# A change to a kernel

A Trainium2 kernel in raw Bass. Each change is traced through the code before it is run; then its result is given, and at the end why.

## The inputs

From the reference program:

~~~python
D_MODEL = 1024
BATCH = 1
SEQ = 256
DEPTH = 2
DEC_BATCH = 1
DEC_SEQ = 512
PAST_LEN = 128
N_MIXERS = 2
D_FF = 2816
FFN_RESIDUAL_WEIGHT = 0.5
CONV_WIDTH = 31
CONV_HALF = CONV_WIDTH // 2
N_HEADS = 8
QK_NOPE_DIM = 128
QK_ROPE_DIM = 64
V_HEAD_DIM = 128
Q_LORA_RANK = 384
KV_LORA_RANK = 256
ROPE_THETA = 10000.0
Q_BLOCK = 128
NORM_EPS = 1e-6
kernel_name = 'hybrid_conformer_mla_encoder'
_drawn_inputs = setup_inputs
def setup_inputs(seed: int = 0) -> dict:
    key = jax.random.key(seed)
    ks = iter(jax.random.split(key, 64))
    def w(shape, fan_in):
        return jax.random.normal(next(ks), shape, jnp.float32) * fan_in ** -0.5
    def g(n):
        return 1.0 + 0.01 * jax.random.normal(next(ks), (n,), jnp.float32)
    def b(n):
        return 0.01 * jax.random.normal(next(ks), (n,), jnp.float32)
    p = {}
    p['x_prompt'] = jax.random.normal(next(ks), (BATCH, SEQ, D_MODEL), jnp.float32)
    p['x_sample'] = jax.random.normal(next(ks), (DEC_BATCH, DEC_SEQ, D_MODEL), jnp.float32)
    def add_ffn(prefix):
        p[prefix + '_pre_g'] = g(D_MODEL)
        p[prefix + '_w_gate'] = w((D_MODEL, D_FF), D_MODEL)
        p[prefix + '_w_up'] = w((D_MODEL, D_FF), D_MODEL)
        p[prefix + '_w_down'] = w((D_FF, D_MODEL), D_FF)
        p[prefix + '_post_g'] = g(D_MODEL)
    add_ffn('l0_ffn1')
    p['l0_mix_pre_g'] = g(D_MODEL)
    p['l0_conv_w_pw1'] = w((D_MODEL, 2 * D_MODEL), D_MODEL)
    p['l0_conv_b_pw1'] = b(2 * D_MODEL)
    p['l0_conv_w_dw'] = w((CONV_WIDTH, D_MODEL), CONV_WIDTH)
    p['l0_conv_b_dw'] = b(D_MODEL)
    p['l0_conv_ln_g'] = g(D_MODEL)
    p['l0_conv_ln_b'] = b(D_MODEL)
    p['l0_conv_w_pw2'] = w((D_MODEL, D_MODEL), D_MODEL)
    p['l0_conv_b_pw2'] = b(D_MODEL)
    p['l0_mix_post_g'] = g(D_MODEL)
    add_ffn('l0_ffn2')
    add_ffn('l1_ffn1')
    p['l1_mix_pre_g'] = g(D_MODEL)
    p['l1_mla_w_dq'] = w((D_MODEL, Q_LORA_RANK), D_MODEL)
    p['l1_mla_q_norm_g'] = g(Q_LORA_RANK)
    p['l1_mla_w_uq'] = w((Q_LORA_RANK, N_HEADS * (QK_NOPE_DIM + QK_ROPE_DIM)), Q_LORA_RANK)
    p['l1_mla_w_dkv'] = w((D_MODEL, KV_LORA_RANK + QK_ROPE_DIM), D_MODEL)
    p['l1_mla_kv_norm_g'] = g(KV_LORA_RANK)
    p['l1_mla_w_uk'] = w((KV_LORA_RANK, N_HEADS * QK_NOPE_DIM), KV_LORA_RANK)
    p['l1_mla_w_uv'] = w((KV_LORA_RANK, N_HEADS * V_HEAD_DIM), KV_LORA_RANK)
    p['l1_mla_w_o'] = w((N_HEADS * V_HEAD_DIM, D_MODEL), N_HEADS * V_HEAD_DIM)
    p['l1_mix_post_g'] = g(D_MODEL)
    add_ffn('l1_ffn2')
    return p
def setup_inputs(seed=0):
    import zlib
    import numpy as np
    out = dict(_drawn_inputs(seed))
    spreads = {}
    factors = {'l0_ffn1_pre_g': 7.749,
     'l0_ffn1_post_g': 8.0,
     'l0_mix_pre_g': 7.321,
     'l0_conv_b_pw1': 4.33,
     'l0_conv_ln_g': 5.233,
     'l0_conv_ln_b': 4.063,
     'l0_mix_post_g': 7.168,
     'l0_ffn2_pre_g': 8.0,
     'l0_ffn2_post_g': 8.0,
     'l1_ffn1_pre_g': 8.0,
     'l1_ffn1_post_g': 8.0,
     'l1_mix_pre_g': 8.0,
     'l1_mla_q_norm_g': 8.0,
     'l1_mla_kv_norm_g': 8.0,
     'l1_mix_post_g': 64.0,
     'l1_ffn2_pre_g': 64.0,
     'l1_ffn2_post_g': 64.0,
     'l0_conv_b_dw': 4.219,
     'l0_conv_b_pw2': 3.575}
    for name, (base, spread) in spreads.items():
        noise = np.random.default_rng([zlib.crc32(name.encode()), seed]).standard_normal(out[name].shape)
        drawn = base * np.exp(spread * noise) if base else spread * noise
        out[name] = __import__('jax').numpy.asarray(drawn.astype(out[name].dtype))
    for name, factor in factors.items():
        out[name] = (out[name] * factor).astype(out[name].dtype)
    return out
~~~

## The kernel

This version passes the check below. Parts that the changes do not touch are left out, as marked.

~~~python
from contextlib import ExitStack
from itertools import count
import concourse.bass as bass
from concourse import mybir
F32 = mybir.dt.float32
F32R = mybir.dt.float32r
I32 = mybir.dt.int32
ALU = mybir.AluOpType
ACT = mybir.ActivationFunctionType
AX_X = mybir.AxisListType.X
P = 128
D_MODEL = 1024
KT = D_MODEL // P
D_FF = 2816
PROMPT, SAMPLE = 256, 512
TOK = PROMPT + SAMPLE
TILES = TOK // P
HALF = TOK // 2
WIDE = 512
EPS = 1e-6
SUBS = ("ffn", "conv", "ffn", "ffn", "mla", "ffn")
# ... lines 22 to 27 stand in the diff
TAPS = 31
CHAINED_CHUNKS, SPREAD_CHUNKS = (0, 1, 2, 4, 6), (3, 5, 7)
# ... lines 30 to 33 left out
PRODUCTS = [sum(POOL_TAPS[:c]) for c in range(CHAINS + 1)]
# ... lines 35 to 41 left out
PHASES = 4
GROUP = P // PHASES
# ... lines 44 to 46 left out
OUT_N = FAR + SAMPLE // PHASES
# ... lines 48 to 52 left out
NOPE, ROPE, VDIM = 128, 64, 128
Q_RANK, KV_RANK = 384, 256
QT, KVT = Q_RANK // P, KV_RANK // P
LAT = QT + KVT + 1
KV_COLS = KV_RANK + ROPE
# ... lines 58 to 67 left out
def factor(b):
    return 0.5 if SUBS[b] == "ffn" else 1.0
RING = 8
MLA_SLOTS = (0, 1, 2, 3, 4, 5, 6, 7, 0, 1, 2, 3, 0, 1, 2, 3, 0, 1, 2, 4, 5, 6, 7)
# ... lines 72 to 81 stand in the diff
                UNIT[name] = len(SLOT)
                SLOT.append(slots[i])
                LOADED.append(i < loaded)
            free[turn % 2] = [slots[i] for i in after]
            return turn + 1
# ... lines 87 to 92 left out
        else:
            for c0, n in FFN_BLOCKS:
                for c in range(c0, c0 + n, 2):
                    if c < PLAIN:
                        turn = group([("column", b, c + k, g) for k in range(2) for g in range(2)])
                    else:
# ... lines 99 to 104 stand in the diff
UNITS = len(SLOT)
LOADS = [sum(SLOT[i] == SLOT[u] and LOADED[i] for i in range(u + 1)) for u in range(UNITS)]
# ... lines 107 to 113 stand in the diff
    return UNIT0[b] + 2 * c if SUBS[b] == "conv" else UNIT["column", b, c, 0]
def row_unit(b, c, h=0):
    if SUBS[b] == "ffn":
        return UNIT["row", b, c // 2 * 2, h]
    return UNIT0[b] + (2 * KT if SUBS[b] == "conv" else 15) + c
# ... lines 119 to 123 left out
VECS = _col
PRE_ROW, POST_ROW, PW2_ROW, Q_ROW, KV_ROW, ROWS = 0, 6, 12, 13, 14, 15
# ... lines 126 to 131 stand in the diff
SUMS_BEHIND = {2: (0,), 3: (1, 2), 4: (3, 4, 5), 5: (6, 7, 8), 6: (9, 10, 11), 9: (12,), 12: (13,), 15: (14,), 18: (15,)}
SUMS_READY = {i: SUM_STEPS.index((i, "p")) + 1 for i in range(1, 5)}
# ... lines 134 to 142 left out
class Plan:
    def __init__(self):
# ... lines 145 to 151 stand in the diff
        self.clock = 0.0
        self.free_at = {}
# ... lines 154 to 158 left out
    def add(self, us, *step):
        self.steps.append(step)
        self.clock += us
    def free(self, unit, *event):
        self.freed[unit] = event
        self.free_at[unit] = self.clock
    def weights(self, ahead=7.0, until=None):
        while self.task < len(TASKS):
            kind, u = TASKS[self.task]
            if until is not None and u > until:
                break
# ... lines 170 to 184 stand in the diff
    s = Plan()
    def up(b, c, half, middle=()):
        q = s.q[b, c, half]
        s.weights(until=column_unit(b, c) + 1)
# ... lines 189 to 197 left out
        for c, half in order:
            s.q[b, c, half] = len(s.q)
    def down(b, n, t, h, j):
        c0, nc = blocks(b)[n]
        d = len(s.d)
        s.d[b, n, t, h] = d
        ffn, last = SUBS[b] == "ffn", n == len(blocks(b)) - 1
        s.weights(until=row_unit(b, c0 + nc - 1, h))
# ... lines 206 to 209 left out
        elif t == TILES - 1 and h == 1:
            for c in range(c0, c0 + nc):
                s.free(row_unit(b, c), "out", d + 1)
        s.weights()
# ... lines 214 to 219 stand in the diff
            for k, last in ((0, 2), (2, 4), (3, 5), (1, 6)):
                if i == last:
                    s.free(u + k, "pair", 7 * m + i + 1)
# ... lines 223 to 228 stand in the diff
        if not more:
            for t in range(TILES + 1):
# ... lines 231 to 346 left out
        splits(until=row_unit(b, 5))
# ... lines 348 to 351 left out
        for i, (c, half) in enumerate(order):
# ... lines 353 to 370 left out
    for b, kind in enumerate(SUBS):
# ... lines 372 to 383 left out
        if kind == "ffn":
            first = [(c, half) for half in range(2) for c in range(PLAIN)]
            number_ups(b, first)
            opening(b, first)
            for n, (c0, nc) in enumerate(FFN_BLOCKS):
# ... lines 389 to 395 stand in the diff
                            for k in SUMS_BEHIND.get(8 + TILES * h + t, ()) if n == 0 else ():
                                s.add(0, "block_sum", b, k)
            last_down(b)
        elif kind == "conv":
            first = [(c, half) for half in range(2) for c in range(2)]
# ... lines 401 to 511 left out
def trunk(nc, x_in, weights, vectors, rows, rope_in, spread_in, bias_in, ident_in, y_out, x_kept):
    work = plan()
    with ExitStack() as ctx:
        place, spot = [(nc.sbuf_base + 31) // 32 * 32], {}
# ... lines 516 to 522 left out
        def over(name, shape, offset, dt=F32):
            return nc.alloc_sbuf_tensor_at(name, shape, dt, offset=offset)
        def sem(name):
            return ctx.enter_context(nc.semaphore(name))
# ... lines 527 to 529 left out
        hid = sbuf("hid", [P, 2, 4, TOK], F32R)
        w_hi = sbuf("w_hi", [P, RING, D_MODEL], F32R)
        w_stage = sbuf("w_stage", [P, RING, D_MODEL])
        w_lo = over("w_lo", [P, RING, D_MODEL], spot["w_stage"], F32R)
        g_pre = sbuf("g_pre", [P, D_MODEL])
        g_post = sbuf("g_post", [P, D_MODEL])
# ... lines 536 to 539 left out
        rope = sbuf("rope", [P, TILES, 2, ROPE])
        stat = sbuf("stat", [P, 2, TILES, 8])
        pair = sbuf("pair", [P, 2, 6, 2])
# ... lines 543 to 547 left out
        sums = {1: over("sum1", [P, 2, 4, HALF], spare, F32R), 2: over("sum2", [P, 2, 4, HALF], spot["x"], F32R),
                3: over("sum3", [P, 2, 4, HALF], spot["x"] + block_bytes, F32R), 4: xn[:, :, 0:4, 0:HALF]}
        raw_sums = {i: over(f"raw_sum{i}", [P, 2, 4, HALF], at) for i, at in (
            (1, spare), (2, spot["x"]), (3, spot["x"] + block_bytes))}
        raw_sums[4] = over("raw_sum4", [P, 2, KT, TOK], spot["xn"])[:, :, 0:4, 0:HALF]
        first_p, r_sum, u_sum = (over(n, [P, HALF], spare + block_bytes + i * HALF * 4)
# ... lines 554 to 559 stand in the diff
        co = over("co", [P, KT, TOK], spot["hid"])
        pacc = over("pacc", [P, 2, CONV_OUT], spare)
# ... lines 562 to 588 left out
        ps = ctx.enter_context(nc.psum_tensor("ps", [P, 8, WIDE], F32))
        x_loaded = [sem(f"x_loaded{t}") for t in range(TILES)]
        vec_loaded, ident_loaded, rope_loaded = sem("vec_loaded"), sem("ident_loaded"), sem("rope_loaded")
        pre_loaded, post_loaded, lat_g_loaded = sem("pre_loaded"), sem("post_loaded"), sem("lat_g_loaded")
        w_loaded = [sem(f"w_loaded{s}") for s in range(RING)]
        w_rounded, w_split = sem("w_rounded"), sem("w_split")
        up_full, act_done, prod_done, h_hi, up_done = (
            sem(n) for n in ("up_full", "act_done", "prod_done", "h_hi", "up_done"))
        out_full, y_done, y_sq, y_gain, x_done, x_sq = (
            sem(n) for n in ("out_full", "y_done", "y_sq", "y_gain", "x_done", "x_sq"))
        xn_ready, turn_full, turn_hi, turn_done = (
            sem(n) for n in ("xn_ready", "turn_full", "turn_hi", "turn_done"))
        newton = sem("newton")
# ... lines 602 to 607 stand in the diff
        spread_loaded = [sem(f"spread_loaded{g}") for g in range(GROUPS)]
        sent = [sem(f"sent{g}") for g in range(GROUPS)]
        brought = [sem(f"brought{c}") for c in SPREAD_CHUNKS]
        ln_full, ln_stat, ln_xh, ln_back, ln_act, ln_hi, ln_done = (
            sem(n) for n in ("ln_full", "ln_stat", "ln_xh", "ln_back", "ln_act", "ln_hi", "ln_done"))
# ... lines 613 to 623 left out
        def cols(half):
            return slice(half * HALF, (half + 1) * HALF)
        def toks(t):
            return slice(t * P, (t + 1) * P)
        def half_row(h):
            return slice(h * WIDE, (h + 1) * WIDE)
# ... lines 630 to 640 left out
        def sum_parts(b, i, part):
# ... lines 642 to 651 left out
            if part == "s":
                return lo, lo, hi, ALU.add
# ... lines 654 to 659 stand in the diff
            return c - max(s for s, _ in FFN_BLOCKS if s <= c)
        def wait_free(engine, u):
            if before(u) is None:
                return
            what, n = work.freed[before(u)]
            if what == "up":
                engine.wait_ge(up_full, n)
            elif what == "out":
                engine.wait_ge(out_full, n)
            elif what == "pair":
                engine.wait_ge(pair_full, n)
            elif what == "latent":
# ... lines 672 to 677 stand in the diff
            return xn[rows_, i, h + 1, cols_] if h + 1 < HEADS else qr7[i][rows_, cols_]
        def keys_of(h, i):
# ... lines 680 to 703 left out
        def quarter(j):
            return slice(j * GROUP, (j + 1) * GROUP)
# ... lines 706 to 711 left out
        block = ctx.enter_context(nc.Block())
        @block.sync
        def _(sp):
            def row(to, n, loaded):
                sp.dma_start(to, rows[n:n + 1, :].broadcast_to([P, D_MODEL])).then_inc(loaded, 16)
# ... lines 717 to 756 left out
            load_x(5)
# ... lines 758 to 781 stand in the diff
                if u == UNIT0[2]:
                    sp.wait_ge(y_done, work.out_start[1] + 2 * TILES)
# ... lines 784 to 789 stand in the diff
                                 ).then_inc(lat_g_loaded, 16)
                wait_free(sp, u)
# ... lines 792 to 824 left out
        def _(pool):
            done = [0, 0]
            for kind, *at in work.steps:
# ... lines 828 to 831 left out
                if kind == "rope_q" and at[0] < 4:
# ... lines 833 to 835 left out
                    for h in (2 * at[0], 2 * at[0] + 1):
                        other = own_rows(h + 1)
                        for i in range(2):
                            if h + i > 0:
                                pool.wait_ge(blanks, 2 * h + i)
                            pool.wait_ge(w_split, done[0])
                            pool.memset(qr(h, i, other, slice(0, TOK)).bitcast(F32), 0.0).then_inc(blanks, 1)
                elif kind == "split":
                    u, = at
# ... lines 845 to 852 stand in the diff
                                       ALU.subtract).then_inc(w_split, 1)
                elif kind == "sums":
# ... lines 855 to 889 left out
                elif kind == "back":
                    t, = at
                    for i in range(2):
                        k = slice(4 * i, 4 * i + 4)
                        pool.wait_ge(ln_hi, 2 * t + i + 1)
                        pool.tensor_tensor(xn[:, 1, k, toks(t)], zs[:, t % 2, k, :], xn[:, 0, k, toks(t)].bitcast(F32),
# ... lines 896 to 905 stand in the diff
                    pe.matmul(ps[:, bank, 0:n], by[:, 0:P], by[:, 0:n], start=True, stop=True)
            def both(t, k, c):
                return [t[:, i, k, c] for i in range(2)]
            def unit(u, c0, n):
                return [t[:, SLOT[u], c0:c0 + n] for t in (w_hi, w_lo)]
            def flat(s0, s1, c0, n):
                return [t[:, s0:s1, :].rearrange("p a n -> p (a n)")[:, c0:c0 + n] for t in (w_hi, w_lo)]
# ... lines 913 to 919 stand in the diff
                            pe.wait_ge(y_done, work.out_end[b - 1] - 4 + 2 * r)
# ... lines 921 to 933 left out
            def winograd(b, c, g, i, m):
# ... lines 935 to 948 stand in the diff
                    mm = mm3(ps[:, PAIR_BANKS[g][i % 3], 0:HALF], unit(u + unit_, column * WIDE + k * P, P),
                             [input_block(a, j, k) for j in range(2)], k == 0, k == 3)
                mm.then_inc(pair_full, 1)
            def down(b, n, t, h, j, d):
                c0, nc_ = blocks(b)[n]
# ... lines 954 to 962 stand in the diff
                    pass
                elif SUBS[b] == "conv":
                    pe.wait_ge(ln_done, 2 * t + n + 1)
                else:
                    pe.wait_ge(o_done, 3 * (c0 + nc_ - 1) + t // 2 + 1)
# ... lines 968 to 970 left out
                elif j < 2:
                    pe.wait_ge(y_done, d - 1)
                elif 4 <= j < 8:
                    pe.wait_ge(y_done, d - 3)
                elif j >= 10:
# ... lines 976 to 992 stand in the diff
                pe.wait_ge(xn_ready, no + 1)
                for i in range(2):
                    if t in (2, 4) and b > 0:
                        pe.wait_ge(y_done, work.out_end[b - 1] - (2 if t == 2 else 0))
# ... lines 997 to 1041 left out
            def back(t):
                base = LN_BANKS[t % 3]
                for i in range(2):
                    pe.wait_ge(ln_xh, 2 * t + i + 1)
                    for k in range(4 * i, 4 * i + 4):
                        mm = pe.transpose(ps[:, base + i, k % 4 * P:(k % 4 + 1) * P],
                                          xh[:, t % 2, k * P:(k + 1) * P], ident[:, :])
                    mm.then_inc(ln_back, 1)
                if t == 0:
# ... lines 1051 to 1057 stand in the diff
                    pe.wait_ge(lat_done, i - 3)
                n = Q_RANK if which == "q" else KV_COLS
                for k in range(KT):
                    w = flat(0, 3, k * n, n) if which == "q" else flat(4, 8, k * n, n)
                    mm = mm3(ps[:, i % 4, 0:n], both(xn, k, toks(t)), w, k == 0, k == KT - 1)
                mm.then_inc(lat_full, 1)
            def lat_turn(which, t):
# ... lines 1065 to 1067 left out
                else:
                    last = {3: ("q", 5), 4: ("kv", 2), 5: ("kv", 3)}.get(t, (which, t - 1)) if which == "kv" else (which, t - 1)
                    pe.wait_ge(lat_turned, work.lat_turn[last] + 1)
                bank, c0 = lat_bank(which, t), 0 if which == "q" else Q_RANK
                for k in range(3):
                    src = key_tok[t] if c0 + k * P == Q_RANK + KV_RANK else lat_tok[:, t, c0 + k * P:c0 + (k + 1) * P]
                    mm = pe.transpose(ps[:, bank, k * P:(k + 1) * P], src, ident[:, :])
# ... lines 1075 to 1081 stand in the diff
                    pe.wait_ge(rq_done, t - 1)
                for k in range(QT):
                    mm = mm3(ps[:, t % 2, :], both(lat, k, toks(t)), flat(4, 8, KT * KV_COLS + k * WIDE, WIDE),
                             k == 0, k == QT - 1)
                mm.then_inc(rq_full, 1)
# ... lines 1087 to 1095 left out
            def proj(h, i):
# ... lines 1097 to 1099 left out
                if no < 2:
                    pe.wait_ge(lat_done, 11 + no)
                    pe.wait_ge(lat_turned, work.lat_turn["q", 3 * no + 2] + 1)
                else:
                    pe.wait_ge(proj_done, no - 1)
# ... lines 1105 to 1117 stand in the diff
                else:
                    u = UNIT0[4] + KV_UNIT[p]
                    for t in range(4) if i == 4 else range(4, 6):
                        for k in range(KVT):
                            mm = mm3(ps[:, bank, t % 4 * P:(t % 4 + 1) * P], both(lat, QT + k, toks(t)),
# ... lines 1123 to 1164 left out
            for kind, *at in work.steps:
# ... lines 1166 to 1168 left out
                    up_middle(*at)
                elif kind == "pair":
# ... lines 1171 to 1176 stand in the diff
                    taps(*at)
# ... lines 1178 to 1196 left out
                    value(*at)
# ... lines 1198 to 1205 stand in the diff
                act.activation(w_hi[:, s, 0:n], w_stage[:, s, 0:n], ACT.Copy).then_inc(w_rounded, 1)
            def up(b, c, half, part, q):
# ... lines 1208 to 1223 left out
            def winograd(b, c, g, i, m):
# ... lines 1225 to 1230 left out
                elif i in (2, 4, 5, 6):
                    o = (2, 4, 5, 6).index(i)
                    _, n, chunk, half = PAIR_OUT[o]
                    if g == 0:
                        act.wait_ge(pair_sum, 7 * m + n)
# ... lines 1236 to 1243 stand in the diff
                    act.wait_ge(sum_step, 16 * FFNS.index(b) + n + 1)
                    act.activation(sums[i][:, 0], raw_sums[i][:, 1], ACT.Copy).then_inc(sum_hi, 1)
            def spill(b, t):
                act.wait_ge(xn_ready, norm_no(b, t) + 1)
                act.dma_start(x_kept[toks(t), :], x[:, t, :]).then_inc(spilled, 16)
# ... lines 1249 to 1360 left out
            for kind, *at in work.steps:
# ... lines 1362 to 1364 left out
                if kind == "split":
                    split(*at)
                elif kind == "up":
# ... lines 1368 to 1373 stand in the diff
                    spill(*at)
# ... lines 1375 to 1409 left out
        def _(dve):
# ... lines 1411 to 1469 left out
            def winograd(b, c, g, i, m):
# ... lines 1471 to 1475 left out
                def out_of(o):
                    return bank(PAIR_OUT[o][0]) if g else gates[o]
                def times_gate(o):
# ... lines 1479 to 1490 stand in the diff
                    low(2)
# ... lines 1492 to 1514 left out
                elif i == 6:
                    dve.wait_ge(pair_sum, 7 * m + 4)
# ... lines 1517 to 1522 stand in the diff
                if (i, part) == (4, "h"):
                    dve.wait_ge(up_full, work.q[b, PLAIN - 1, 0] + 1)
# ... lines 1525 to 1776 left out
            for kind, *at in work.steps:
# ... lines 1778 to 1780 left out
                if kind == "lat_norm" and not waited[1]:
                    dve.wait_ge(rope_loaded, 16)
# ... lines 1783 to 1785 left out
                elif kind == "pair":
# ... lines 1787 to 1792 stand in the diff
                    post(*at)
# ... lines 1794 to 1835 left out
def kernel(**inputs):
# ... lines 1837 to 1846 left out
    def put(t):
        nonlocal u
        t = t.reshape(P, -1)
        units[u, :, :t.shape[1]] = t
        u += 1
# ... lines 1852 to 1855 left out
    for kind, pre in WEIGHT_SETS:
        if kind == "ffn":
            gate, up, down = (a[pre + n] for n in ("w_gate", "w_up", "w_down"))
            for c0, n in FFN_BLOCKS:
                for c in range(c0, c0 + n, 2):
# ... lines 1861 to 1866 stand in the diff
        elif kind == "conv":
# ... lines 1868 to 1906 left out
        c0 = SPREAD_CHUNKS[g // PHASES] * P + g % PHASES * GROUP
# ... lines 1908 to 1922 left out
    rope = np.stack([np.concatenate([cos, cos], 1), np.concatenate([-sin, sin], 1)], 1)
    rope = rope.reshape(TILES, P, 2, ROPE).transpose(1, 0, 2, 3)
# ... lines 1925 to 1937 left out
~~~

## The check

Each version is built for the chip and then run in the instruction-level simulator with its race detector on. The run must end, and the outputs must be finite and agree with the reference within bounds. A version can fail by a data race, a semaphore race, a deadlock, NaN or inf, wrong values, a read of memory that it has not written, or a refusal by the build. The simulator fills memory that was never written with NaN and refuses most reads of bytes that still belong to an earlier tile.

## Change 1, to the kernel above

~~~diff
--- before.py
+++ after.py
@@ -22,6 +22,7 @@
 CHUNKS = D_FF // P
 FFN_BLOCKS = ((0, 4), (4, 2), (6, 4), (10, 4), (14, 4), (18, 4))
 PLAIN = 4
+MIXED = (6, 10, 14)
 FFNS = [b for b, kind in enumerate(SUBS) if kind == "ffn"]
 ROW_BLOCKS = ((0, 4), (4, 4))
 HEAD_BLOCKS = ((0, 3), (3, 1), (4, 4))
@@ -72,10 +73,12 @@
 DQ, LATENT_W = 0, 4
 QN_UNIT, KV_UNIT = (3, 9, 11, 13), (8, 10, 12, 14)
 UNIT0, SLOT, LOADED, UNIT, SUM_NO = [], [], [], {}, {}
+MIX_NO, AUX = {}, set()
+FIRST_TURN = (1, 0, 0, 1, 0, 0)
 def place_units():
     for b, kind in enumerate(SUBS):
         UNIT0.append(len(SLOT))
-        free, turn = [list(range(4)), list(range(4, 8))], 0
+        free, turn = [list(range(4)), list(range(4, 8))], FIRST_TURN[b]
         def group(names, loaded=4, after=(0, 1, 2, 3)):
             slots = free[turn % 2]
             for i, name in enumerate(names):
@@ -99,6 +102,13 @@
                         for g in range(2):
                             SUM_NO[len(SLOT)] = len(SUM_NO)
                             turn = group([("pair", b, c, g, k) for k in range(4)], 2, (0, 2, 3, 1))
+                if c0 in MIXED:
+                    MIX_NO[len(SLOT)] = len(MIX_NO)
+                    AUX.add(len(SLOT) + 3)
+                    turn = group([("mix", b, c0, w) for w in ("B11", "B21", "T2", "B12")], 4, (3, 0, 1, 2))
+                    MIX_NO[len(SLOT)] = len(MIX_NO)
+                    turn = group([("mix", b, c0, w) for w in ("T1", "T3", "B22", "T4")])
+                    continue
                 turn = group([("row", b, c, h) for h in range(2) for c in range(c0, c0 + n, 2)], 4,
                              (0, 1, 2, 3) if n == 4 else (2, 3, 0, 1))
 place_units()
@@ -107,7 +117,9 @@
 WHERE = [sum(LOADED[:u]) for u in range(UNITS)]
 TASKS = []
 for _u in range(UNITS):
-    TASKS += ([("sums", _u)] if _u in SUM_NO else []) + [("split", _u)]
+    TASKS += ([("sums", _u)] if _u in SUM_NO else [("mix_sums", _u)] if _u in MIX_NO else [])
+    TASKS += [("split", _u)] if _u not in AUX else []
+SPLITS = [sum(_i not in AUX for _i in range(_u + 1)) for _u in range(UNITS)]
 def blocks(b):
     return {"ffn": FFN_BLOCKS, "conv": ROW_BLOCKS, "mla": HEAD_BLOCKS}[SUBS[b]]
 def column_unit(b, c):
@@ -126,6 +138,11 @@
 PRODUCTS7 = (("A11", "B11"), ("S2", "T2"), ("A12", "B21"), ("S3", "T3"), ("S1", "T1"), ("A22", "T4"), ("S4", "B22"))
 PAIR_UNIT = {"B11": (0, 0), "B21": (0, 1), "T3": (1, 0), "B22": (1, 1), "T1": (2, 0), "T2": (2, 1), "T4": (3, 0)}
 PAIR_BANKS = ((0, 1, 2), (3, 6, 7))
+MIXES = (("A11", "B11", (0, 1, 2), True, 0, 0), ("A12", "B21", (4, 5, 4), True, 0, 0),
+         ("S2", "T2", (0, 1, 2), False, 0, 1), ("S1", "T1", (3, 6, 7), True, 3, 1),
+         ("S3", "T3", (0, 1, 2), False, 3, 1), ("S4", "B22", (3, 6, 7), False, 0, 1),
+         ("A22", "T4", (0, 1, 2), False, 3, 0))
+MIX_BLOCKS = ("A21", "A12", "A11", "A22")
 PAIR_OUT = ((2, 2, 0, 1), (4, 5, 1, 0), (5, 6, 0, 0), (6, 7, 1, 1))
 SUM_STEPS = [(1, "h"), (1, "l"), (1, "s"), (3, "h"), (3, "l"), (3, "s"), (1, "p"), (2, "h"),
              (2, "l"), (2, "s"), (3, "p"), (2, "p"), (4, "h"), (4, "l"), (4, "s"), (4, "p")]
@@ -145,7 +162,8 @@
         self.steps = []
         self.q = {}
         self.d = {}
-        self.pairs = {}
+        self.mix = {}
+        self.pairs, self.lows = {}, [0]
         self.lat, self.lat_turn = {}, {}
         self.up_start, self.up_end, self.out_start, self.out_end = [], [], [], []
         self.freed = {}
@@ -170,15 +188,23 @@
             if until is None and u >= self.limit:
                 break
             if until is None:
-                first = max([i for i in SUM_NO if i <= u], default=-9)
-                need = range(u, u + 4) if kind == "sums" else (() if u < first + 4 else (u,))
+                first = max([i for i in (*SUM_NO, *MIX_NO) if i <= u], default=-9)
+                need = range(u, u + 4) if kind in ("sums", "mix_sums") else (() if u < first + 4 else (u,))
                 if any(before(i) is not None and (before(i) not in self.free_at or self.clock < self.free_at[before(i)]
                                                   + (ahead if LOADED[i] else 0.0)) for i in need):
                     break
             self.add(0.0, kind, u)
+            if kind == "mix_sums" and u + 3 in AUX:
+                self.free(u + 3, "mix", 3 * MIX_NO[u] + 2)
             self.task += 1
             if until is None:
                 break
+def block_start(c):
+    return max(s for s, _ in FFN_BLOCKS if s <= c)
+def mixed(c):
+    return block_start(c) in MIXED
+def mix_no(b, c):
+    return MIX_NO[UNIT["mix", b, block_start(c), "B11"]] // 2
 def before(u):
     return max((i for i in range(u) if SLOT[i] == SLOT[u]), default=None)
 def plan():
@@ -214,6 +240,8 @@
     def products(b, c, g):
         m, u = len(s.pairs), UNIT["pair", b, c, g, 0]
         s.pairs[b, c, g] = m
+        if g == 1:
+            s.lows.append(s.lows[-1] + (3 if mixed(c) else 4))
         for i in range(7):
             s.weights(until=u + (0, 2, 2, 2, 2, 3, 3)[i])
             s.add(2.08, "pair", b, c, g, i, m)
@@ -223,6 +251,20 @@
             if (c, g, i) == (CHUNKS - 2, 1, 3):
                 s.add(0, "reload", b)
             s.weights()
+    def mixes(b, n):
+        c0 = FFN_BLOCKS[n][0]
+        for i, (_, w, *_) in enumerate(MIXES):
+            u = UNIT["mix", b, c0, w]
+            for t in range(3):
+                d = len(s.d)
+                s.d[b, n, i, t] = d
+                s.weights(until=u)
+                s.add(1.37, "mix", b, n, i, t, d)
+                if t == 2:
+                    s.free(u, "out", d + 1)
+                s.weights()
+            if i < 2:
+                s.add(0, "late_sum", b, n, i)
     def last_down(b):
         n = len(blocks(b)) - 1
         more = b + 1 < len(SUBS)
@@ -389,7 +431,11 @@
                 for c in range(max(c0, PLAIN), c0 + nc, 2):
                     for g in range(2):
                         products(b, c, g)
-                if n < len(FFN_BLOCKS) - 1:
+                    if mixed(c):
+                        s.add(0, "mix_sum", b, c)
+                if mixed(c0):
+                    mixes(b, n)
+                elif n < len(FFN_BLOCKS) - 1:
                     for h in range(2):
                         for t in range(TILES):
                             down(b, n, t, h, TILES * h + t)
@@ -554,6 +600,14 @@
                                  for i, n in enumerate(("first_p", "r_sum", "u_sum")))
         gates = [act_out[:, 0, 0:HALF], act_out[:, 1, 0:HALF], junk[:, 0:HALF], junk[:, WIDE:WIDE + HALF]]
         assert room >= block_bytes + 3 * HALF * 4, room
+        mix_bytes = 2 * 2 * HALF * 4
+        mix_at = {"A11": spot["hid"], "A12": spot["hid"] + mix_bytes, "A22": spot["hid"] + 2 * mix_bytes,
+                  "S1": spot["hid"] + 3 * mix_bytes, "S2": spot["g_pre"]}
+        mix = {n: over(f"mix_{n}", [P, 2, 2, HALF], at, F32R) for n, at in mix_at.items()}
+        raw_mix = {n: over(f"raw_mix_{n}", [P, 2, 2, HALF], at) for n, at in mix_at.items()}
+        mix["S3"], mix["S4"] = mix["A11"], mix["A12"]
+        raw_a21 = over("raw_a21", [P, 2, HALF], spot["rope"])
+        raw_s4 = [over("raw_s4", [P, HALF], spot["g_pre"] + mix_bytes), r_sum]
         y_gained = over("y_gained", [P, D_MODEL], spot["xn"])
         blank = over("blank", [P, 2 * P], spot["hid"])
         cin = over("cin", [P, CIN_SLOTS, D_MODEL], spot["y"])
@@ -602,6 +656,7 @@
         pair_full, pair_first, pair_sum, gate_done, pair_prod, pair_hi, pair_done = (sem(n) for n in (
             "pair_full", "pair_first", "pair_sum", "gate_done", "pair_prod", "pair_hi", "pair_done"))
         sum_step, sum_hi, w_sum, spilled = (sem(n) for n in ("sum_step", "sum_hi", "w_sum", "spilled"))
+        mix_w, mix_raw, mix_hi, mix_lo = (sem(n) for n in ("mix_w", "mix_raw", "mix_hi", "mix_lo"))
         pads, taps_full, tap_done, product_done, pool_added, conv_done = (sem(n) for n in (
             "pads", "taps_full", "tap_done", "product_done", "pool_added", "conv_done"))
         bias_loaded, gathered = sem("bias_loaded"), sem("gathered")
@@ -654,6 +709,10 @@
             return sums[i][:, 1], lo, sums[i][:, 0].bitcast(F32), ALU.subtract
         def sum_group(u):
             return next((i for i in range(u - 3, u + 1) if i in SUM_NO), None)
+        def mix_group(u):
+            return next((i for i in range(u - 3, u + 1) if i in MIX_NO), None)
+        def mix_sums_done(u):
+            return 3 * MIX_NO[u] + 2 if u + 3 in AUX else 3 * (MIX_NO[u] - 1) + 6
         def unit_columns(u):
             return WIDE if sum_group(u) == u - 3 else D_MODEL
         def hid_chunk(c):
@@ -672,6 +731,8 @@
                 engine.wait_ge(lat_full, n)
             elif what == "proj":
                 engine.wait_ge(proj_full, n)
+            elif what == "mix":
+                engine.wait_ge(mix_w, n)
             else:
                 engine.wait_ge(pv_full, n)
         def qr(h, i, rows_, cols_):
@@ -758,24 +819,25 @@
             load(3)
             load(4)
             load(5)
-            row(g_post[:, :], POST_ROW, post_loaded)
             sp.dma_start(vec[:, :], vectors).then_inc(vec_loaded, 16)
-            sp.dma_start(rope[:, :, :, :], rope_in).then_inc(rope_loaded, 16)
             load(6)
             load(7)
             for u in [i for i in range(RING, UNITS) if LOADED[i]]:
                 for b, kind in enumerate(SUBS):
-                    middle = UNIT0[b] + (KV_UNIT[1] if kind == "mla" else 9)
                     if kind == "conv":
                         continue
-                    if u == middle and b > 0:
-                        sp.wait_ge(y_gain, TILES * b)
+                    middle = UNIT0[b] + KV_UNIT[1] if kind == "mla" else UNIT["pair", b, FFN_BLOCKS[-1][0], 0, 0]
+                    if u == middle:
+                        if kind == "ffn":
+                            sp.wait_ge(y_done, work.d[b, len(FFN_BLOCKS) - 2, len(MIXES) - 1, 2] + 1)
+                        if b > 0:
+                            sp.wait_ge(y_gain, TILES * b)
                         row(g_post[:, :], POST_ROW + b, post_loaded)
                     if u == middle and kind != "mla" and b + 1 < len(SUBS):
                         sp.wait_ge(xn_ready, TILES * (b + 1))
                         row(g_pre[:, :], PRE_ROW + b + 1, pre_loaded)
                 if u == UNIT0[1] + 12:
-                    sp.wait_ge(pair_done, 4 * (CHUNKS - PLAIN) // 2)
+                    sp.wait_ge(pair_done, work.lows[(CHUNKS - PLAIN) // 2])
                     sp.dma_start(out_bias[:, :], bias_in).then_inc(bias_loaded, 16)
                     load_spread(0)
                     load_spread(1)
@@ -784,6 +846,7 @@
                     row(g_pre[:, :], PRE_ROW + 2, pre_loaded)
                 if u == UNIT0[4] + LATENT_W:
                     sp.wait_ge(out_full, work.out_end[3])
+                    sp.dma_start(rope[:, :, :, :], rope_in).then_inc(rope_loaded, 16)
                     sp.dma_start(lat_g[:, 0:Q_RANK], rows[Q_ROW:Q_ROW + 1, 0:Q_RANK].broadcast_to([P, Q_RANK])
                                  ).then_inc(lat_g_loaded, 16)
                     sp.dma_start(lat_g[:, Q_RANK:], rows[KV_ROW:KV_ROW + 1, 0:KV_RANK].broadcast_to([P, KV_RANK])
@@ -845,8 +908,10 @@
                     s = SLOT[u]
                     if u > UNIT0[4]:
                         pool.wait_ge(blanks, done[1])
-                    pool.wait_ge(w_rounded, u + 1)
+                    pool.wait_ge(w_rounded, SPLITS[u])
                     n, first = unit_columns(u), sum_group(u)
+                    if mix_group(u) is not None:
+                        pool.wait_ge(mix_w, mix_sums_done(mix_group(u)))
                     if first is not None:
                         pool.wait_ge(w_sum, 4 * SUM_NO[first] + 4)
                     pool.tensor_tensor(w_lo[:, s, 0:n], w_stage[:, s, 0:n], w_hi[:, s, 0:n].bitcast(F32),
@@ -896,10 +961,10 @@
                                            ALU.subtract).then_inc(ln_done, 1)
         @block.tensor
         def _(pe):
-            def mm3(out, a, m, start, stop):
-                pe.matmul(out, a[0], m[0], start=start, stop=False)
-                pe.matmul(out, a[0], m[1], start=False, stop=False)
-                return pe.matmul(out, a[1], m[0], start=False, stop=stop)
+            def mm3(out, a, m, start, stop, chained=False):
+                pe.matmul(out, a[0], m[0], start=start, stop=False, skip_group_check=chained)
+                pe.matmul(out, a[0], m[1], start=False, stop=False, skip_group_check=chained)
+                return pe.matmul(out, a[1], m[0], start=False, stop=stop, skip_group_check=chained)
             def keep_busy(bank, count, by=ident):
                 n = by.shape[1]
                 for _ in range(count):
@@ -913,7 +978,7 @@
             def up(b, c, half, part, q):
                 bank, u, r = 2 * (q % 2), column_unit(b, c), q - work.up_start[b]
                 if part == 0:
-                    pe.wait_ge(w_split, u + 2)
+                    pe.wait_ge(w_split, SPLITS[u + 1])
                     pe.wait_ge(turn_done, 2 * norm_no(b, 3 * half + 3))
                     if r < 2:
                         if b > 0:
@@ -935,14 +1000,17 @@
                 u, (a, w) = UNIT["pair", b, c, g, 0], PRODUCTS7[i]
                 unit_, column = PAIR_UNIT[w]
                 if i == 0:
-                    pe.wait_ge(pair_done if g else gate_done, 4 * (m // 2))
-                pe.wait_ge(w_split, u + (1, 3, 3, 3, 3, 4, 4)[i])
+                    pe.wait_ge(*((pair_done, work.lows[m // 2]) if g else (gate_done, 4 * (m // 2))))
+                pe.wait_ge(w_split, SPLITS[u + (0, 2, 2, 2, 2, 3, 3)[i]])
                 if a[0] == "S":
                     pe.wait_ge(sum_step, 16 * FFNS.index(b) + SUMS_READY[int(a[1])])
+                if i < 3 and g == 0 and c == block_start(c) and block_start(c - 1) in MIXED:
+                    last = FFN_BLOCKS.index((block_start(c - 1), 4))
+                    pe.wait_ge(y_done, work.d[b, last, len(MIXES) - 1, i] + 1)
                 if i == 3:
                     pe.wait_ge(pair_first, m + 1)
                 elif i == 5 and g:
-                    pe.wait_ge(pair_done, 4 * (m // 2) + 1)
+                    pe.wait_ge(*((pair_prod, 4 * (m // 2) + 1) if mixed(c) else (pair_done, work.lows[m // 2] + 1)))
                 elif i >= 4:
                     pe.wait_ge(pair_sum, 7 * m + i - 3)
                 for k in range(4):
@@ -954,9 +1022,9 @@
                 last = n == len(blocks(b)) - 1
                 if SUBS[b] == "ffn":
                     if t == 0:
-                        pe.wait_ge(w_split, row_unit(b, c0 + nc_ - 1, h) + 1)
+                        pe.wait_ge(w_split, SPLITS[row_unit(b, c0 + nc_ - 1, h)])
                 elif j == 0 and SUBS[b] == "conv":
-                    pe.wait_ge(w_split, row_unit(b, c0 + nc_ - 1) + 1)
+                    pe.wait_ge(w_split, SPLITS[row_unit(b, c0 + nc_ - 1)])
                 if SUBS[b] == "mla" and (n, t, h) == (0, 0, 0):
                     pe.wait_ge(proj_done, 6 * HEADS)
                 if SUBS[b] == "ffn":
@@ -976,17 +1044,38 @@
                     pe.wait_ge(y_done, d - 5)
                 for k in range(nc_):
                     if SUBS[b] == "mla" and (t, h) == (0, 0):
-                        pe.wait_ge(w_split, row_unit(b, c0 + k) + 1)
+                        pe.wait_ge(w_split, SPLITS[row_unit(b, c0 + k)])
                     if SUBS[b] == "ffn" and t in (0, 3) and h == 0:
                         if n == 0:
                             pe.wait_ge(up_done, work.q[b, k, t // 3] + 1)
                         elif k % 2 == 0:
-                            pe.wait_ge(pair_done, 4 * (work.pairs[b, c0 + k, 1] // 2) + (3 if t == 0 else 4))
+                            pe.wait_ge(pair_done, work.lows[work.pairs[b, c0 + k, 1] // 2] + (3 if t == 0 else 4))
                     if SUBS[b] == "ffn":
                         src, w = both(hid, k, toks(t)), unit(row_unit(b, c0 + k, h), k % 2 * WIDE, WIDE)
                     else:
                         src, w = both(xn, c0 + k, toks(t)), unit(row_unit(b, c0 + k), h * WIDE, WIDE)
                     mm = mm3(ps[:, out_bank(b, last, j), :], src, w, k == 0, k == nc_ - 1)
+                mm.then_inc(out_full, 1)
+            def mix_product(b, n, i, t, d):
+                c0 = FFN_BLOCKS[n][0]
+                no, p = mix_no(b, c0), work.pairs[b, c0 + 2, 1] // 2
+                a, w, banks, first, _, _ = MIXES[i]
+                u = UNIT["mix", b, c0, w]
+                if t == 0:
+                    pe.wait_ge(w_split, SPLITS[u])
+                    if a in ("A11", "A22"):
+                        pe.wait_ge(pair_done, work.lows[p] + (2 if a == "A11" else 3))
+                    elif a[0] == "S":
+                        pe.wait_ge(mix_lo, 7 * no + {"S2": 3, "S1": 4, "S3": 5, "S4": 7}[a])
+                if i == 1:
+                    pe.wait_ge(y_done, work.d[b, n, 1, 0] + 1 if t == 2 else work.d[b, n, 0, 0])
+                elif i == 3:
+                    pe.wait_ge(pair_prod, 4 * (p + 1))
+                elif i > 1:
+                    pe.wait_ge(y_done, work.d[b, n, {2: 0, 4: 2, 5: 3, 6: 4}[i], t] + 1)
+                for e in range(2):
+                    mm = mm3(ps[:, banks[t], :], [mix[a][:, j, e, toks(t)] for j in range(2)], unit(u, e * WIDE, WIDE),
+                             first and e == 0, e == 1, chained=i != 1)
                 mm.then_inc(out_full, 1)
             def turn(b, t):
                 no = norm_no(b, t)
@@ -1051,7 +1140,7 @@
                     keep_busy(4, 10)
             def latent(which, t, i):
                 pe.wait_ge(turn_done, 2 * norm_no(4, t + 1))
-                pe.wait_ge(w_split, UNIT0[4] + (3 if which == "q" else 7))
+                pe.wait_ge(w_split, SPLITS[UNIT0[4] + (2 if which == "q" else 6)])
                 if i < 4:
                     pe.wait_ge(y_done, work.out_end[3] - 5 + i)
                 else:
@@ -1075,7 +1164,7 @@
                 mm.then_inc(lat_turn_full, 1)
             def rope_q(t):
                 pe.wait_ge(lat_turned, work.lat_turn["q", t] + 1)
-                pe.wait_ge(w_split, UNIT0[4] + 8)
+                pe.wait_ge(w_split, SPLITS[UNIT0[4] + 7])
                 if t < 2:
                     pe.wait_ge(lat_done, 9 + t)
                 else:
@@ -1105,13 +1194,13 @@
                     pe.wait_ge(lat_turned, 2 * TILES)
                 if i < 2:
                     u = UNIT0[4] + QN_UNIT[p]
-                    pe.wait_ge(w_split, u + 1)
+                    pe.wait_ge(w_split, SPLITS[u])
                     for k in range(QT):
                         mm = mm3(ps[:, bank, 0:HALF], unit(u, k * 2 * P + e, P), both(lat, k, cols(i)),
                                  k == 0, k == QT - 1)
                 elif i < 4:
                     u = UNIT0[4] + KV_UNIT[p]
-                    pe.wait_ge(w_split, u + 1)
+                    pe.wait_ge(w_split, SPLITS[u])
                     for k in range(KVT):
                         mm = mm3(ps[:, bank, 0:HALF], unit(u, k * 4 * P + e, P), both(lat, QT + k, cols(i - 2)),
                                  k == 0, k == KVT - 1)
@@ -1171,6 +1260,8 @@
                     winograd(*at)
                 elif kind == "down":
                     down(*at)
+                elif kind == "mix":
+                    mix_product(*at)
                 elif kind == "turn":
                     turn(*at)
                 elif kind == "taps":
@@ -1198,8 +1289,12 @@
         @block.scalar
         def _(act):
             def split(u):
-                s, n, first = SLOT[u], unit_columns(u), sum_group(u)
-                if first is None or u == first:
+                s, n, first, of = SLOT[u], unit_columns(u), sum_group(u), mix_group(u)
+                if of is not None and of + 3 in AUX and u == of + 2:
+                    act.wait_ge(mix_w, 3 * MIX_NO[of] + 2)
+                elif of is not None and of + 3 not in AUX and u != of + 2:
+                    act.wait_ge(mix_w, 3 * (MIX_NO[of] - 1) + {0: 3, 1: 4, 3: 6}[u - of])
+                elif first is None or u == first:
                     act.wait_ge(w_loaded[s], 16 * LOADS[u])
                 else:
                     act.wait_ge(w_sum, 4 * SUM_NO[first] + (0, 3, 2, 4)[u - first])
@@ -1236,8 +1331,26 @@
                         act.activation(gates[o], gates[o], ACT.Silu).then_inc(gate_done, 1)
                     else:
                         act.wait_ge(pair_prod, 4 * no + o + 1)
-                        act.activation(hid[:, 0, hid_chunk(c) + chunk, cols(half)], ps[:, PAIR_BANKS[1][i % 3], 0:HALF],
-                                       ACT.Copy).then_inc(pair_hi, 1)
+                        if not mixed(c):
+                            act.activation(hid[:, 0, hid_chunk(c) + chunk, cols(half)],
+                                           ps[:, PAIR_BANKS[1][i % 3], 0:HALF], ACT.Copy).then_inc(pair_hi, 1)
+                        elif o > 0:
+                            act.activation(mix[MIX_BLOCKS[o]][:, 0, hid_chunk(c) // 2, :], gates[o], ACT.Copy
+                                           ).then_inc(pair_hi, 1)
+            def mix_sum(b, c):
+                no, e = mix_no(b, c), hid_chunk(c) // 2
+                for k, name in ((2, "S2"), (1, "S1")):
+                    act.wait_ge(mix_raw, 8 * no + 4 * e + k)
+                    act.activation(mix[name][:, 0, e, :], raw_mix[name][:, 1, e, :], ACT.Copy).then_inc(mix_hi, 1)
+            def late_sum(b, n, i):
+                no = mix_no(b, FFN_BLOCKS[n][0])
+                act.wait_ge(out_full, work.d[b, n, i, 2] + 1)
+                act.wait_ge(mix_raw, 8 * no + 8)
+                if i == 0:
+                    act.activation(mix["S3"][:, 0], raw_a21[:, :, :], ACT.Copy).then_inc(mix_hi, 1)
+                else:
+                    for e in range(2):
+                        act.activation(mix["S4"][:, 0, e, :], raw_s4[e][:, :], ACT.Copy).then_inc(mix_hi, 1)
             def block_sum(b, n):
                 i, part = SUM_STEPS[n]
                 if part == "s":
@@ -1368,6 +1481,10 @@
                     up(*at)
                 elif kind == "pair":
                     winograd(*at)
+                elif kind == "mix_sum":
+                    mix_sum(*at)
+                elif kind == "late_sum":
+                    late_sum(*at)
                 elif kind == "block_sum":
                     block_sum(*at)
                 elif kind == "spill":
@@ -1479,12 +1596,19 @@
                     if g:
                         dve.wait_ge(pair_sum, 7 * m + PAIR_OUT[o][1])
                         dve.wait_ge(gate_done, 4 * no + o + 1)
-                        dve.tensor_tensor(out_of(o), gates[o], out_of(o), ALU.mult).then_inc(pair_prod, 1)
+                        to = out_of(o) if not mixed(c) else raw_a21[:, hid_chunk(c) // 2, :] if o == 0 else gates[o]
+                        dve.tensor_tensor(to, gates[o], out_of(o), ALU.mult).then_inc(pair_prod, 1)
                 def low(o):
-                    if g:
+                    if g and mixed(c):
+                        if o > 0:
+                            block, e = mix[MIX_BLOCKS[o]], hid_chunk(c) // 2
+                            dve.wait_ge(pair_hi, work.lows[no] + o)
+                            dve.tensor_tensor(block[:, 1, e, :], gates[o], block[:, 0, e, :].bitcast(F32),
+                                              ALU.subtract).then_inc(pair_done, 1)
+                    elif g:
                         _, _, chunk, half = PAIR_OUT[o]
                         at_ = hid_chunk(c) + chunk
-                        dve.wait_ge(pair_hi, 4 * no + o + 1)
+                        dve.wait_ge(pair_hi, work.lows[no] + o + 1)
                         dve.tensor_tensor(hid[:, 1, at_, cols(half)], out_of(o), hid[:, 0, at_, cols(half)].bitcast(F32),
                                           ALU.subtract).then_inc(pair_done, 1)
                 if i == 6:
@@ -1517,6 +1641,60 @@
                     summed(out_of(3), first_p)
                     times_gate(3)
                     low(3)
+            def mix_sums(u):
+                n, slots = 3 * MIX_NO[u], [w_stage[:, SLOT[u + i], :] for i in range(4)]
+                for i in range(4):
+                    dve.wait_ge(w_loaded[SLOT[u + i]], 16 * LOADS[u + i])
+                if u + 3 in AUX:
+                    b11, _, b22, b12 = slots
+                    dve.tensor_tensor(b12, b12, b11, ALU.subtract).then_inc(mix_w, 1)
+                    dve.wait_ge(mix_w, n + 1)
+                    dve.tensor_tensor(b22, b22, b12, ALU.subtract).then_inc(mix_w, 1)
+                else:
+                    b11, b12, b22, b21 = slots
+                    dve.tensor_tensor(b11, b12, b11, ALU.subtract).then_inc(mix_w, 1)
+                    dve.tensor_tensor(b12, b22, b12, ALU.subtract).then_inc(mix_w, 1)
+                    dve.tensor_tensor(b21, b21, b22, ALU.subtract).then_inc(mix_w, 1)
+                    dve.wait_ge(mix_w, n + 2)
+                    dve.tensor_tensor(b21, b21, b11, ALU.add).then_inc(mix_w, 1)
+            def mix_sum(b, c):
+                no, e = mix_no(b, c), hid_chunk(c) // 2
+                raw = 8 * no + 4 * e
+                a11, a12, a22 = gates[2], gates[1], gates[3]
+                s1, s2 = raw_mix["S1"][:, 1, e, :], raw_mix["S2"][:, 1, e, :]
+                a21 = raw_a21[:, e, :]
+                dve.wait_ge(pair_prod, 4 * (work.pairs[b, c, 1] // 2) + 4)
+                dve.tensor_tensor(s1, a21, a22, ALU.add).then_inc(mix_raw, 1)
+                dve.wait_ge(mix_raw, raw + 1)
+                dve.tensor_tensor(s2, s1, a11, ALU.subtract).then_inc(mix_raw, 1)
+                dve.tensor_tensor(a21, a11, a21, ALU.subtract).then_inc(mix_raw, 1)
+                dve.wait_ge(mix_raw, raw + 2)
+                dve.tensor_tensor(raw_s4[e][:, :], a12, s2, ALU.subtract).then_inc(mix_raw, 1)
+                dve.wait_ge(mix_raw, raw + 4)
+                for k, name, low in ((1, "S2", s2), (2, "S1", s1)):
+                    dve.wait_ge(mix_hi, 7 * no + 2 * e + k)
+                    dve.tensor_tensor(mix[name][:, 1, e, :], low, mix[name][:, 0, e, :].bitcast(F32), ALU.subtract
+                                      ).then_inc(mix_lo, 1)
+            def late_sum(b, n, i):
+                no = mix_no(b, FFN_BLOCKS[n][0])
+                dve.wait_ge(out_full, work.d[b, n, i, 2] + 1)
+                if i == 0:
+                    dve.wait_ge(mix_hi, 7 * no + 5)
+                    dve.tensor_tensor(mix["S3"][:, 1], raw_a21[:, :, :], mix["S3"][:, 0].bitcast(F32), ALU.subtract
+                                      ).then_inc(mix_lo, 1)
+                else:
+                    for e in range(2):
+                        dve.wait_ge(mix_hi, 7 * no + 6 + e)
+                        dve.tensor_tensor(mix["S4"][:, 1, e, :], raw_s4[e][:, :], mix["S4"][:, 0, e, :].bitcast(F32),
+                                          ALU.subtract).then_inc(mix_lo, 1)
+            def mix_out(b, n, i, t, d):
+                _, _, banks, _, row, h = MIXES[i]
+                dst = y[:, row + t, half_row(h)]
+                dve.wait_ge(out_full, d + 1)
+                last = {1: 0, 4: 3, 5: 2}.get(i)
+                if last is not None:
+                    dve.wait_ge(y_done, work.d[b, n, last, t] + 1)
+                dve.tensor_tensor(dst, dst, ps[:, banks[t], :], ALU.add).then_inc(y_done, 1)
             def block_sum(b, n):
                 i, part = SUM_STEPS[n]
                 f = FFNS.index(b)
@@ -1787,6 +1965,14 @@
                     winograd(*at)
                 elif kind == "block_sum":
                     block_sum(*at)
+                elif kind == "mix_sums":
+                    mix_sums(*at)
+                elif kind == "mix_sum":
+                    mix_sum(*at)
+                elif kind == "mix":
+                    mix_out(*at)
+                elif kind == "late_sum":
+                    late_sum(*at)
                 elif kind == "down":
                     down(*at)
                 elif kind == "post":
@@ -1861,6 +2047,14 @@
                     for part, k in ((gate, 0), (up, 0), (gate, 1), (up, 1)) if c < PLAIN else (
                             (gate, 0), (gate, 1), (up, 0), (up, 1)):
                         columns(part, c + k)
+                if c0 in MIXED:
+                    def quarter(name):
+                        r, h = int(name[1]) - 1, int(name[2]) - 1
+                        put(np.concatenate([down[k * P:(k + 1) * P, h * WIDE:(h + 1) * WIDE]
+                                            for k in (c0 + r, c0 + r + 2)], 1))
+                    for name in ("B11", "B21", "B22", "B12", "B11", "B12", "B22", "B21"):
+                        quarter(name)
+                    continue
                 for h in range(2):
                     for c in range(c0, c0 + n, 2):
                         put(np.concatenate([down[k * P:(k + 1) * P, h * WIDE:(h + 1) * WIDE] for k in (c, c + 1)], 1))
~~~

### Trace

1. Hunks in order.
- Constants: `MIXED`, `FIRST_TURN`, `MIX_NO`, `AUX`. Two groups of four "mix" units replace the row group in blocks 6, 10, 14.
- Tasks: "mix_sums" is added, AUX units get no split, and `SPLITS` counts splits.
- Tables and plan: `MIXES`, `MIX_BLOCKS`, `lows`, `mixes`, late sums, and an AUX free on `mix_w`.
- SBUF: `mix_*` lie over hid and g_pre, `raw_a21` over rope, `raw_s4` over g_post and r_sum.
- Semaphores: `mix_w`, `mix_raw`, `mix_hi`, `mix_lo`.
- SP: g_post and rope load later, and the FFN middle moves to the pair unit of block 18.
- Pool, PE, ACT and DVE: `SPLITS` replaces `u + 1`, and there are new mix routines.
- Host: quarters are packed in a new order.

2. Algebra. The host order is B11, B21, B22, B12 and then B11, B12, B22, B21. Group 1 forms T1 = B12-B11 in slot 3, then T2 = B22-T1 in slot 2. Group 2 forms T1 in slot 0, T3 = B22-B12 in slot 1, and B21-B22+T1 = -(T2-B21) in slot 3. Banks 0-2 hold P1, then P1+S2T2, then +S3T3, then +A22T4. Banks 3, 6, 7 hold S1T1, then +S4B22. The outputs are C11 = P1+A12B21, C12 = U2+P5+P3, C22 = P5+U3, and C21 = U3 minus the classical P4. Rows and halves in `MIXES` match. `quarter` takes chunks (c0+r, c0+r+2), and `PAIR_OUT` with `MIX_BLOCKS` gives o=0 A21 (chunk 0, half 1), A12, A11, A22. The values agree.

3. `mix_w` counts. Is `n + 2` too small before T4's second add, which needs three operations done? n = 3·1 = 3 for the second group, and group 1 incremented only 2, so n+2 = 5 means three operations of group 2. ACT waits 3, 4 and 6 for T1, T3 and T4. Pool waits 2 or 6 before `w_lo` overwrites the staged bytes that DVE reads. The counts hold, and each pair of groups adds 6.

4. Space. hid is 2·4·768·4 = 24576 bytes, and four mix blocks of 6144 fill it exactly. S2 takes 6144 from g_pre and `raw_s4[0]` takes 1536 more: 7680 of the 8192 of g_pre plus the adjacent g_post. `raw_a21` is 3072 bytes, exactly rope's 6·2·64·4.

5. Lifetimes of the overlaid rows. FFN b's g_post (and the next g_pre) load only after `work.d[b, len(FFN_BLOCKS) - 2, len(MIXES) - 1, 2] + 1`, the last add of block 14's mix. S2 and raw_s4 have been consumed by then. Rope loads after `out_end[3]`. In FFN 5 rope is overwritten after the attention, whose outputs feed the pairs.

6. Does that SP wait deadlock? With a 1.37 µs step, block 18's first "sums" can enter the plan near mix product 11, after T4's split. Its loads then wait for product 21's add. The blocked engines are Pool, whose loop has `elif kind == "sums":`, and ACT, whose next split waits for `w_loaded`. ACT's late sums come after i=0 and i=1, earlier in the steps. Splits T1 to T4 precede the sums in task order. The remaining mix work is PE and DVE only, and DVE takes only "mix_sums" among the printed tasks. The loop is not closed, so SP is released.

7. AUX slot. `free(u+3, "mix", 3*MIX_NO+2)` releases B12's slot after T2 has read it, and SP waits for that count through `wait_free`. The order `(3, 0, 1, 2)` hands that slot to the next group first. Group 1 slots free at i=0, 1, 2 and group 2 slots at i=3, 4, 5, 6, each by the `out_full` count of t=2.

8. Pair counters. `lows` adds 3 for a mixed pair and 4 otherwise. ACT increments `pair_hi` for o>0 only, and DVE waits `lows[no] + o`, so the numbers 1, 2, 3 match. The product i=5 with g=1 reuses bank 7, last used by o=0. There is no `pair_done` for that o now, but `pair_prod ... + 1` covers the DVE read, and ACT no longer reads that bank. After nine pairs the total is 4+18+8 = 30 = `lows[9]`, which the out_bias load waits for.

9. PSUM reuse. Product i=0 starts after `lows[p] + 2`, so the g=0 reads of banks 0-2 are over. i=3 waits `pair_prod` 4(p+1) before banks 3, 6, 7. i=2, 4, 5, 6 wait the `y_done` of the add that read the same bank. Bank 4's second use waits `d[n,1,0] + 1`. The next block's g=0, i<3 wait for the i=6 add of that bank; the g=1 banks were read at i=5, earlier on DVE. By the Trainium skill's PSUM page a matmul without first_mm adds where the bit is set, and a synchronised mid-group read is allowed. Only the first product of each chain carries start, so the continued sums stand.

10. Activation sums. `mix_raw` runs 1 to 4 per pair: s1, s2, S3 in place, S4. DVE waits raw+1, +2, +4. `mix_hi` and `mix_lo` both run S2, S1 for e=0, then e=1, then S3 (5) and S4 (6, 7). PE waits 3, 4, 5 and 7. Could S3 overwrite A11 while PE reads it? `late_sum` waits `out_full` of product 0, t=2, on both engines, and S4 over A12 does the same for product 1. The split of r_sum's bytes into S4 finishes before the next pair's DVE scratch.

11. Read-after-write on y. The Trainium skill's vector page warns that program order does not make this safe. The adds i=1, 4, 5 wait `y_done` of the earlier add to the same slice. The others were last written in an earlier block; the pair waits in step 9 cover blocks 10 and 14. For block 6 they were written by block 4's downs, which DVE's own `pair_sum` waits in block 6's pairs cover before the mix.

12. Left-out places: Pool's `done[0]` bookkeeping, the body of "sums", and `limit`. No verdict is drawn from them. `skip_group_check` is a new builder argument, used plausibly.

13. Forecast. No fault follows from the printed lines. The riskiest new access is S2 and raw_s4 over the gain rows, closed by SP's `y_done` wait on block 14's last mix. That wait creates no cycle, since PE and DVE alone finish the mix. The version is expected to pass.

Verdict before the run: it passes the check (chance of passing: 73 in 100).

### Result

The version passed the check. It also gave the right result on a Trainium2 chip.

## Why change 1 passed

A near version deadlocked:

~~~text
DeadlockException: Deadlock detected!
simulate(): machine quiescent with 18 timeline(s) still parked — deadlock:
  core 0 I-14544: parked on SemWait { wait: SyncWait { sync_type: semaphore, id: 121, ant_name: Some("w_split"), wait_mode: sem_ge_imm, wait_value: Some(360), wait_reg: None }, receive_overhead_ns: 12 }
  core 0 I-22458: parked on SemWait { wait: SyncWait { sync_type: semaphore, id: 195, ant_name: Some("lat_full"), wait_mode: sem_ge_imm, wait_value: Some(1), wait_reg: None }, receive_overhead_ns: 4 }
[cut]
~~~

From that version to this one:

~~~diff
--- before.py
+++ after.py
@@ -75,8 +75,9 @@
 UNIT0, SLOT, LOADED, UNIT, SUM_NO = [], [], [], {}, {}
 MIX_NO, AUX = {}, set()
+FIRST_TURN = (1, 0, 0, 1, 0, 0)
 def place_units():
     for b, kind in enumerate(SUBS):
         UNIT0.append(len(SLOT))
-        free, turn = [list(range(4)), list(range(4, 8))], 0
+        free, turn = [list(range(4)), list(range(4, 8))], FIRST_TURN[b]
         def group(names, loaded=4, after=(0, 1, 2, 3)):
             slots = free[turn % 2]
~~~

The easiest break is slot parity. An FFN now makes 3 + 3 + 6 + 6 + 6 + 5 = 29 groups, against 26 before. `slots = free[turn % 2]` starting from 0 would therefore put the last row group in slots 0 to 3. `MLA_SLOTS` begins 0, 1, 2, 3, so the MLA's first weights would need the slots of FFN 3's rows, which are freed only with the last downs. `FIRST_TURN = (1, 0, 0, 1, 0, 0)` starts FFN 3 at 1. Its rows take turn 29, slots 4 to 7, and the query weights load early.

The near version lacks that line. An FFN has 114 units, 3 of them in `AUX`, and the conv has 24. Hence 3·111 + 24 = 357 splits precede `UNIT0[4]`, and `SPLITS[UNIT0[4] + (2 if which == "q" else 6)]` is 360 for "q". That is the parked `w_split` value: PE's first latent. With the rows freed that late, the plan places the splits of the three query units behind the first latent, where ACT already waits for `lat_full`, so they are never all split and `lat_full` never reaches 1. The step order itself is left out. The rule is the code's slot order, confirmed by the message.

The trace in hindsight. Step 13 forecast the pass because no fault followed from the printed lines, and it names the closings of steps 5 and 6. The counts of steps 3, 4, 8, 9 and 10 recompute. The main risk was missed: step 1 lists `FIRST_TURN`, and no later step counts an FFN's groups or compares its last half of the ring with the MLA's first slots. Step 6 tested a deadlock at block 18 only; its "near mix product 11" is an estimate, and it leans on the unprinted "sums" body. Step 12 guesses that `skip_group_check` is used plausibly and names the left-out places. The result settles the doubts about `done[0]`, `limit` and the builder argument for this version.

To carry over. When a change alters how many groups take turns on a split weight ring, recount the parity at each hand-over. Check that the next stage's first slots are not the ones freed so late that the splits into them are queued behind the wait on them.
